# A change to a kernel

A Trainium2 kernel in raw Bass. Each change is traced through the code before it is run; then its result is given, and at the end why.

## The inputs

From the reference program:

~~~python
D_MODEL = 2048
BATCH = 1
SEQ = 256
DEPTH = 1
DEC_BATCH = 8
DEC_SEQ = 8
PAST_LEN = 1024
PAGE_SIZE = 128
HEAD_DIM = 64
RW_WIDTH = D_MODEL // 2
RW_HEADS = RW_WIDTH // HEAD_DIM
AT_WIDTH = D_MODEL - RW_WIDTH
AT_HEADS = AT_WIDTH // HEAD_DIM
MIX_WIDTH = RW_WIDTH + AT_WIDTH
DECAY_LORA = 64
ICLR_LORA = 64
GATE_LORA = 128
GN_EPS = 64e-5
IDX_HEADS = 16
IDX_DIM = 64
TOPK_MAX = 256
Q_BLOCK = 128
N_BUCKETS = 32
MAX_DISTANCE = 128
MEM_TOKENS = 256
X_HEADS = 4
X_HEAD_DIM = 128
X_WIDTH = X_HEADS * X_HEAD_DIM
N_GROUPS = 4
EXPERTS_PER_GROUP = 8
N_EXPERTS = N_GROUPS * EXPERTS_PER_GROUP
TOP_K_EXPERT = 2
D_EXPERT = 512
MOE_BLOCK = 64
NORM_EPS = 1e-6
RW_SPLITS = [RW_WIDTH, 2 * RW_WIDTH, 3 * RW_WIDTH, 3 * RW_WIDTH + DECAY_LORA, 3 * RW_WIDTH + DECAY_LORA + ICLR_LORA]
RW_PROJ = 3 * RW_WIDTH + DECAY_LORA + ICLR_LORA + GATE_LORA
AT_PROJ = 3 * AT_WIDTH + IDX_HEADS * IDX_DIM + IDX_DIM + IDX_HEADS
PROJ_WIDTH = RW_PROJ + AT_PROJ
~~~

The reference program's inputs, by name, type and shape:

~~~text
x_prompt: float32 [1, 256, 2048]
x_sample: float32 [8, 8, 2048]
mem_prompt: float32 [1, 256, 2048]
cache_k: float32 [1, 80, 128, 16, 64]
cache_v: float32 [1, 80, 128, 16, 64]
cache_idx_k: float32 [1, 80, 128, 64]
page_table: int32 [8, 8]
state_wkv: float32 [1, 8, 16, 64, 64]
state_shift: float32 [1, 8, 3328]
cache_mem_k: float32 [1, 8, 256, 4, 128]
cache_mem_v: float32 [1, 8, 256, 4, 128]
g_mix: float32 [1, 2048]
w_in: float32 [1, 2048, 7504]
mu_shift: float32 [1, 3328]
rw_w0: float32 [1, 1024]
rw_w2: float32 [1, 64, 1024]
rw_a0: float32 [1, 1024]
rw_a2: float32 [1, 64, 1024]
rw_g2: float32 [1, 128, 1024]
rw_kk: float32 [1, 1024]
rw_ka: float32 [1, 1024]
rw_rk: float32 [1, 16, 64]
rw_ln_g: float32 [1, 1024]
rw_ln_b: float32 [1, 1024]
w_out: float32 [1, 2048, 2048]
g_cross: float32 [1, 2048]
g_mem: float32 [1, 2048]
w_cq: float32 [1, 2048, 512]
w_ck: float32 [1, 2048, 512]
w_cv: float32 [1, 2048, 512]
w_co: float32 [1, 512, 2048]
g_ffn: float32 [1, 2048]
w_rg: float32 [1, 2048, 4]
b_rg: float32 [1, 4]
w_re: float32 [1, 2048, 32]
b_re: float32 [1, 32]
w_e1: float32 [1, 32, 2048, 512]
w_e3: float32 [1, 32, 2048, 512]
w_e2: float32 [1, 32, 512, 2048]
rel_bias: float32 [32, 16]
g_final: float32 [2048]
~~~

## The kernel

This version passes the check below. Parts that the changes do not touch are left out, as marked.

~~~python
import math
from contextlib import ExitStack
import numpy as np
import concourse.bass as bass
from concourse import mybir
F32 = mybir.dt.float32
I32 = mybir.dt.int32
ALU = mybir.AluOpType
ACT = mybir.ActivationFunctionType
AXX = mybir.AxisListType.X
P = 128
D = 2048
KT = D // P
SP_, SS = 256, 64
TOK = SP_ + SS
# ... lines 16 to 19 left out
HP = NH // 2
RWT = 26
# ... lines 22 to 26 left out
CH = 512
CP, CS = 16, 8
# ... lines 29 to 31 left out
XW, XH, MEM = 512, 4, 256
# ... lines 33 to 47 left out
def consts():
# ... lines 49 to 66 left out
    where, at, parts = {}, 0, []
    for n, a in cols:
        a = a.reshape(P, -1).astype(np.float32)
        where[n] = (at, a.shape[1])
        at += a.shape[1]
# ... lines 72 to 84 left out
    at, parts = 0, []
    for n, a in [("cn", cn), ("cns", pad(cns)), ("rep", pad(rep)), ("reph", reph), ("dqq", dqq), ("iota", p[:, None])]:
        a = a.reshape(P, -1).astype(np.float32)
        where[n] = (at, a.shape[1])
        at += a.shape[1]
        parts.append(a)
    out["c_dsa"] = np.ascontiguousarray(np.concatenate(parts, 1))
    at, parts = 0, []
    for n, a in [("ones", np.ones((P, P))), ("upto", p[:, None] <= p[None, :]), ("iota_slots", np.broadcast_to(np.arange(SLOTS), (P, SLOTS)))]:
        a = a.reshape(P, -1).astype(np.float32)
        where[n] = (at, a.shape[1])
        at += a.shape[1]
# ... lines 97 to 108 left out
def view(flat, at, *dims, rows=P):
    letters = "abcdef"[:len(dims)]
    z = flat[0:rows, at:at + math.prod(dims)]
    return z.rearrange(f"p ({' '.join(letters)}) -> p {' '.join(letters)}", **dict(zip(letters[1:], dims[1:]))) if len(dims) > 1 else z
def build(nc, I, O, C):
    st = ExitStack()
    with st:
        def keep(name, shape, dt=F32):
            return st.enter_context(nc.sbuf_tensor(name, shape, dt))
        sems = Semaphores(nc, st)
        sem, pool_dma_sem = sems.new, sems.of_pool_dma
        bank = [st.enter_context(nc.psum_tensor(f"bank{i}", [P, 512], F32)) for i in range(8)]
# ... lines 121 to 124 left out
        fr = keep("fr", [P, RWT, TOK])
        x1 = keep("x1", [P, 3, D])
        xf = x1[:, :, :].rearrange("p t d -> p (t d)")
        ph = (nc, pool_dma_sem, sem, bank, cm, cw, pcol, prm, fr)
        rev_d = nc.dram_tensor("rev_d", (NH, REV), F32, kind="Internal").ap()
        tp_d = nc.dram_tensor("tp_d", (NH, P, 3 * P), F32, kind="Internal").ap()
        bs_d = nc.dram_tensor("bs_d", (NH, T, KEYS), F32, kind="Internal").ap()
        ao_d = nc.dram_tensor("ao_d", (P, HP, TOK), F32, kind="Internal").ap()
        mkv_d = nc.dram_tensor("mkv_d", (2, P, 2, XW), F32, kind="Internal").ap()
        with ExitStack() as work_scope:
            work = work_scope.enter_context(nc.sbuf_tensor("work", [P, 16384], F32))
            wf = work[:, :]
# ... lines 137 to 143 stand in the diff
                     "pti": al("pti", [1, DB * NPG], I32), "nms": al("nms", [SS, KEYS]), "aos": al("aos", [P, HP, SS]), "ss": al("ss", [P, DB, RWT]), **A}
                S["ht"] = al("ht", [P, KT, TOK])
                wproj = al("w", [P, 2, KT, PCH])
                S.update(vtp=view(xf, 0, 2, AT), aop=view(xf, 2048, HP, SP_), ikw=view(xf, 5632, 3, 80), fa=view(wf, 0, ATT, TOK), ik2=view(wf, 10560, TOK),
                         iqs=view(wf, 10880, DB, HP, 2, T), wts=view(wf, 11904, 576), nm=view(wf, 12480, 2, SP_))
                S["ki"] = fr[:, 13:, :].rearrange("p n c -> p (n c)")[:, 0:DB * NPG * HD].rearrange("p (b n d) -> p b n d", b=DB, n=NPG)
                pj = Projection(sems, bank, wproj, S["ht"], S["fa"], fr, I["w_in"][0].rearrange("(kt p) n -> p kt n", p=P))
                project(ph, I, C, pj, rev_d, tp_d, bs_d, S)
                sems.clear()
                dsa_select(ph, I, O, pj, rev_d, tp_d, bs_d, S)
                sems.clear()
                dsa_prompt(ph, I, O, pj, tp_d, ao_d, S)
                sems.clear()
                sample_attention(ph, I, O, C, pj, bs_d, ao_d, S)
                sems.clear()
            with ExitStack() as tmp:
                al = lambda n, s, d=F32: tmp.enter_context(nc.sbuf_tensor(n, s, d))
                R = {"t": [al(f"t{i}", [P, HP, TOK])[:, :, :] for i in range(1, 7)] + [al("ar", [P, 2, HP, TOK])], **A}
# ... lines 162 to 170 stand in the diff
                S = {"mk": al("mk", [P, 2, XW]), "mv": al("mv", [P, 2, XW]), "mkt": al("mkt", [P, XH, MEM]), "qt": al("qt", [P, XH, TOK]),
                     "ckk": al("ckk", [P, 4, 2, XW]), **A}
                mix_out(ph, I, O, mkv_d, S)
                sems.clear()
                cross(ph, I, O, S)
                sems.clear()
        with ExitStack() as tmp:
            al = lambda n, s, d=F32: tmp.enter_context(nc.sbuf_tensor(n, s, d))
            S = {"x1": x1, "hn": al("hn", [P, 3, D]), "cmo": al("cmo", [P, CONSTS["c_moe"].shape[1]]), "c_moe": C["c_moe"],
                 "gates": al("gates", [P, 3, NE]), "slot": al("slot", [P, 3, NE]), "rounds": al("rounds", [P, 1], I32),
                 "gx": al("gx", [P, KT]), "w": al("wexp", [P, RING, 2, 4 * DE]), "s_w": [sems.lasting(f"wexp_in{i}") for i in range(RING)]}
            route(ph, I, S)
            sems.clear()
            experts(ph, I, S)
            sems.clear()
            finish(ph, I, O, S)
class Semaphores:
# ... lines 188 to 193 left out
    def lasting(self, name):
        return self.kept.enter_context(self.nc.semaphore(name))
# ... lines 196 to 212 left out
def norm_to_features(ph, tag, x, sizes, gain, ht, wait_x, tb, scratch, out=None, by_row=False):
    nc, pool_dma_sem, sem, bank, cm, cw, pcol, prm, fr = ph
# ... lines 215 to 235 left out
    def dve(v):
        for t, m in enumerate(sizes):
            v.wait_ge(ssq, t + 1)
            v.tensor_scalar(stats[:m, 1, t:t + 1], stats[:m, 0, t:t + 1], 1.0 / D, EPS, ALU.mult, ALU.add).then_inc(msq, 1)
# ... lines 240 to 242 left out
        for t, m in enumerate(sizes):
            for q in range(KT // 4):
                v.wait_ge(tpm, 4 * t + q + 1)
                v.tensor_tensor(ht[:, 4 * q:4 * q + 4, 128 * t:128 * t + m],
# ... lines 247 to 261 left out
PCH = 256
IQ0, K0, V0, Q0 = 1, 9, 17, 25
FILL_SELECT, FILL_PROMPT, FILL_PROMPT0 = KT * (ATT - K0), 112, 16
class Projection:
    def __init__(self, sems, bank, w, ht, fa, fr, win):
        self.bank, self.w, self.ht, self.win = bank, w, ht, win
        self.s_w = [sems.lasting("win0_in"), sems.lasting("win1_in")]
        self.made, self.taken = sems.lasting("f_made"), sems.lasting("f_taken")
# ... lines 270 to 281 left out
    def load(self, sp, upto):
        while self.sp_at < min(upto, len(self.cols)):
# ... lines 284 to 287 left out
            sp.dma_start(self.w[:, c % 2, :, 0:width], self.win[:, :, col:col + width]).then_inc(self.s_w[c % 2], 16)
            self.sp_at += 1
    def multiply(self, e, count):
        for _ in range(count):
# ... lines 292 to 294 left out
            if k == 0:
                e.wait_ge(self.s_w[c % 2], 16 * (c // 2 + 1))
# ... lines 297 to 310 left out
def project(ph, I, C, pj, rev_d, tp_d, bs_d, S):
    nc, pool_dma_sem, sem, bank, cm, cw, pcol, prm, fr = ph
    ht, ss, cd, pti, ki, ci = S["ht"], S["ss"], S["cd"], S["pti"], S["ki"], I["cache_idx_k"][0]
# ... lines 314 to 323 left out
    s_c, s_x, s_prin = sem("consts_in"), [sem(f"x_in{t}") for t in range(3)], (pool_dma_sem("params_in_pool"), sem("params_in_act"))
# ... lines 325 to 328 left out
    act_n, dve_n, pe_n, (tpr, nt) = norm_to_features(
        ph, "mix", x, [m for _, m in TILES], gain, ht, lambda e, t: e.wait_ge(s_x[t], 16), (6, 7), (junk, stats))
    def load_params(eng, names, s_):
        for name in names:
            r0, k = PRM[name]
            src = (I[name][0] if name != "rw_rk" else I[name][0].rearrange("h d -> (h d)")).rearrange("(r p) -> r p", p=P)
            eng.dma_start(prin[r0 % P:r0 % P + k, r0 // P, :], src).then_inc(s_, 16)
# ... lines 336 to 340 left out
    with nc.Block() as block:
        @block.sync
        def _(sp):
            for t, (t0, m) in enumerate(TILES):
                src = I["x_prompt"][0] if t < 2 else I["x_sample"].rearrange("b t d -> (b t) d")
                sp.dma_start(x[:m, t, :], src[t0 % SP_:t0 % SP_ + m, :]).then_inc(s_x[t], 16)
                if t == 0:
                    sp.dma_start(cm[:, :], C["c_main"]).then_inc(s_c, 16)
            src = I["state_shift"][0].rearrange("b (c p) -> (b c) p", p=P)
            for g in range(2):
                sp.dma_start(ssin[:, g, :], src[104 * g:104 * g + 104, :]).then_inc(s_ss, 16)
            params_in(sp)
            pj.load(sp, 2)
            sp.dma_start(bk, C["c_bkt"]).then_inc(s_bk, 16)
            sp.dma_start(rb[:, :], I["rel_bias"]).then_inc(s_bk, 16)
            sp.dma_start(cd[:, :], C["c_dsa"]).then_inc(s_cd, 16)
# ... lines 357 to 391 left out
        def _(e):
            e.wait_ge(s_c, 16)
# ... lines 394 to 416 left out
def load_recurrent_constants(sp, I, C, S):
    wf, s_lora = S["wf"], S["s_lora"]
    sp.dma_start(view(wf, LORA["w2a2"], NH * HD, rows=64), I["rw_w2"][0]).then_inc(s_lora, 16)
    sp.dma_start(wf[64:P, LORA["w2a2"]:LORA["w2a2"] + NH * HD], I["rw_a2"][0]).then_inc(s_lora, 16)
    sp.dma_start(view(wf, LORA["heads"], CONSTS["c_heads"].shape[1]), C["c_heads"]).then_inc(s_lora, 16)
    sp.dma_start(view(wf, MEMX, 2, D), I["mem_prompt"][0].rearrange("(t p) d -> p t d", p=P)).then_inc(S["s_memx"], 16)
    sp.dma_start(view(wf, LORA["g2"], NH * HD), I["rw_g2"][0]).then_inc(s_lora, 16)
def load_memory_weights(sp, I, S, c):
    dst = view((S["wf"], S["xf"])[c % 2], MEMW[c % 2], KT, PCH)
    src = I[("w_ck", "w_cv")[c // 2]][0].rearrange("(kt p) n -> p kt n", p=P)[:, :, PCH * (c % 2):PCH * (c % 2) + PCH]
    sp.dma_start(dst, src).then_inc(S["s_wm"][c % 2], 16)
def rwkv_prepare(ph, I, O, C, mkv_d, R):
    nc, pool_dma_sem, sem, bank, cm, cw, pcol, prm, fr = ph
    t1, t2, t3, t4, t5, t6, ar = R["t"]
    wf, s_lora, s_memx, s_wm = R["wf"], R["s_lora"], R["s_memx"], R["s_wm"]
# ... lines 432 to 443 left out
    ns_made, nr_root, nr_ready, nb_made, nb_read = [sem(n) for n in ("norm_sums", "norm_root", "norm_recip", "norm_spread", "norm_spread_read")]
# ... lines 445 to 451 left out
    with nc.Block() as block:
        @block.sync
        def _(sp):
# ... lines 455 to 458 left out
            for i, n in enumerate(("mk_p", "mv_p")):
                sp.wait_ge(mem_taken, 4 * i + 4)
                sp.dma_start(mkv_d[i], mkv[:, i, :, :]).then_inc(s_mkv, 16)
                for t in range(2):
                    sp.dma_start(O[n][0, 0].rearrange("s h d -> s (h d)")[P * t:P * t + P, :], mkv[:, i, t, :]).then_inc(s_mkv, 16)
            sp.wait_ge(s_mkv, 96)
        @block.vector
        def _(v):
# ... lines 467 to 473 left out
            for j in range(HP):
                v.wait_ge(nb_made, j + 1)
                v.tensor_tensor(t4[:, j, :], t4[:, j, :], bank[4 + j % 2][:, 0:TOK], ALU.mult).then_inc(nb_read, 1)
            v.wait_ge(mem_root, 2)
            v.reciprocal(rstd, root).then_inc(mem_rstd, 1)
            v.wait_ge(nb_read, HP)
# ... lines 480 to 506 left out
        def _(a):
            a.activation(fr[0:64, 24, :], fr[0:64, 24, :], ACT.Tanh).then_inc(squashed, 1)
            a.activation(fr[:, 25, :], fr[:, 25, :], ACT.Sigmoid).then_inc(squashed, 1)
# ... lines 510 to 533 left out
            for t in range(2):
                a.activation(root[:, t:t + 1], ssq[:, t:t + 1], ACT.Sqrt, scale=1.0 / D, bias=eps).then_inc(mem_root, 1)
# ... lines 536 to 548 left out
            for j in range(8):
                take(24 + j, fr[:, j, :], ACT.Copy)
# ... lines 551 to 553 left out
        def _(e):
            at = [0]
            def memory(count):
                for _ in range(count):
                    g, k = divmod(at[0], KT)
                    c, t = divmod(g, 2)
# ... lines 560 to 566 left out
                    at[0] += 1
# ... lines 568 to 578 left out
            for kind in ("decay", "iclr", "norm", "bonus", "gate"):
                if kind == "norm":
# ... lines 581 to 586 left out
                    for j in range(HP):
                        if j >= 2:
                            e.wait_ge(nb_read, j - 1)
                        e.matmul(bank[4 + j % 2][:, 0:TOK], hs.to_features(j), nr[:, :], start=True, stop=True).then_inc(nb_made, 1)
# ... lines 591 to 600 left out
                for j in range(8):
                    c = slice(j * P, (j + 1) * P)
                    lhs, rhs = {"decay": (w2a2[0:64, c], fr[0:64, 24, :]), "iclr": (w2a2[64:P, c], fr[64:P, 24, :]),
                                "bonus": (cw("bones"), t5[:, j, :]),
                                "gate": (g2[:, c], fr[:, 25, :])}[kind]
                    if n >= 4:
                        e.wait_ge(z_read, n - 3)
                    e.matmul(bank[n % 4][:, 0:TOK], lhs, rhs, start=True, stop=True).then_inc(z_made, 1)
# ... lines 609 to 615 stand in the diff
    kk, vv = fr[:, 8:16, :], fr[:, 16:24, :]
    with ExitStack() as tmp:
        al = lambda n, s, d=F32: tmp.enter_context(nc.sbuf_tensor(n, s, d))
        sta = al("sta", [P, 4, HD])
        ends = al("ends", [P, HP, 24])
    wf, xf = R["wf"], R["xf"]
    mts, nns, qys = view(wf, 0, 2, 4, 8, HD), view(wf, 4096, 2, 4, 8, HD), view(wf, 8192, 2, 2, 4, P)
    tm, ab, ak, a1 = view(wf, 10240, 2, 4, P), view(wf, 11264, 4, 2, P), view(wf, 12288, 4, 2, P), view(wf, 13312, 4, P)
    pw, xx = view(wf, 13824, 2, 2, 4, P), view(wf, 15872, 4, P)
    bx, vx, wx = view(xf, 0, 2, 8, P), view(xf, 2048, 2, 8, P), view(xf, 4096, 4, 8, HD)
    tms, bxs, vxs = view(wf, 10240, 4, 4, HD), view(xf, 0, 4, 8, HD), view(xf, 2048, 4, 8, HD)
# ... lines 627 to 632 left out
    tm_made, tm_read, ab_made, ab_read = sem("tm_made"), sem("tm_read"), sem("ab_made"), sem("ab_read")
    akv_made, x_begun, xm_made, x_added = sem("akv_made"), sem("x_begun"), sem("xm_made"), sem("x_added")
    sq_made, sq_read, bv_spread, w_spread = sem("sq_made"), sem("sq_read"), sem("bv_spread"), sem("w_spread")
    map_made, map_read, add_read, qy_read = sem("map_made"), sem("map_read"), sem("add_read"), sem("qy_read")
    qy_made, add_made = sem("qy_made"), sem("add_made")
# ... lines 638 to 648 left out
    GROUPS = [(hg, ti) for hg in range(2) for ti in (2, 0, 1)]
    NGR = len(GROUPS)
    EXPORTS = [(hg, b) for hg in range(2) for b in list(range(DB)) + [None]]
    def quads():
        k = 0
        for gi, (hg, ti) in enumerate(GROUPS):
            t0, m = TILES[ti]
            for q in range(1 if ti == 2 else 2):
                yield k, 2 * gi + q, gi, hg, ti, t0, m, q, 4 * hg + 2 * q
                k += 1
# ... lines 659 to 664 left out
    def parts(gi, place):
# ... lines 666 to 668 left out
        c, odd = divmod(place, 2)
# ... lines 670 to 680 left out
    with nc.Block() as block:
        @block.sync
        def _(sp):
            n = 0
            sp.wait_ge(ends_ready, 2)
            for hg in range(2):
                for b in range(DB):
                    if n >= 2:
# ... lines 689 to 694 stand in the diff
            def send(gi, places):
                for place in places:
                    for part, cg, c in parts(gi, place):
                        if part != "export":
                            continue
                        hg, b = EXPORTS[n[0]]
                        n[0] += 1
                        g.wait_ge(so_read, n[0])
                        dst = (O["wkv_p"][0, 0] if b is None else O["wkv_s"][0, b])[8 * hg:8 * hg + 8]
                        g.dma_start(dst.rearrange("h i j -> i h j"), so[:, (n[0] - 1) % 2, :, :].rearrange("i a (p j) -> i (a p) j", p=2)).then_inc(so_out[(n[0] - 1) % 2], 16)
            for k, f0, gi, hg, ti, t0, m, q, hp in quads():
# ... lines 706 to 722 left out
            send(NGR, range(16))
# ... lines 724 to 726 left out
        def _(a):
# ... lines 728 to 737 left out
            for k, f0, gi, hg, ti, t0, m, q, hp in quads():
                for p_ in range(2):
                    a.wait_ge(tm_made, 2 * k + p_ + 1)
                    if k:
                        a.wait_ge(qy_made, k)
# ... lines 743 to 762 left out
                for f in range(f0, f0 + (2 if ti == 2 else 1)):
# ... lines 764 to 766 left out
                    ins.then_inc(map_read, 1)
                for place in places(ti, q, 6) + places(ti, q, 7):
                    chain(gi, place)
            for place in range(16):
                chain(NGR, place)
        @block.vector
        def _(v):
# ... lines 774 to 778 left out
            def chain(gi, place):
                for part, cg, c in parts(gi, place):
                    hg, ti = GROUPS[cg]
                    t0, _ = TILES[ti]
                    C = CP if ti < 2 else CS
# ... lines 784 to 809 left out
                    v.tensor_tensor(yt[:, 4 * hg:4 * hg + 4, t0 + C * c:t0 + C * (c + 1)],
                                    bank[CHB][:, 0:4 * C].rearrange("p (a t) -> p a t", a=4),
                                    qys[:, buf, 1, :, C * c:C * (c + 1)], ALU.add).then_inc(y_read, 1)
                    n["ready"] += 1
                    v.wait_ge(st_ready, n["ready"])
            for k, f0, gi, hg, ti, t0, m, q, hp in quads():
                two = cw("ab16" if ti < 2 else "ab8").rearrange("s (a t) -> s a t", a=2)
                low = cw("lo16" if ti < 2 else "lo8")
                for i in range(2 if ti == 2 else 0):
                    v.wait_ge(ab_made, 6 * k + 2 * i + 2)
                    v.tensor_tensor((ab, ak)[i][:, :, :, 0:m], bank[2 + 2 * i][:, :].rearrange("s (h a t) -> s h a t", h=4, a=2),
                                    two.unsqueeze(1).to_broadcast([P, 4, 2, m]), ALU.mult).then_inc(ab_read, 2)
                if ti == 2:
                    v.wait_ge(ab_made, 6 * k + 6)
                    v.tensor_tensor(a1[:, :, 0:m], bank[6][:, 0:4 * m].rearrange("s (h t) -> s h t", h=4),
                                    low.unsqueeze(1).to_broadcast([P, 4, m]), ALU.mult).then_inc(ab_read, 2)
                for i in range(4 if ti < 2 else 0):
                    v.wait_ge(ab_made, 6 * k + i + 1)
# ... lines 828 to 831 left out
                for i in range(2 if ti < 2 else 0):
                    v.wait_ge(ab_made, 6 * k + 5 + i)
# ... lines 834 to 858 left out
                v.wait_ge(qy_made, k + 1)
# ... lines 860 to 870 left out
        def _(e):
            n = {"step": 0, "ready": 0, "load": 0, "export": 0}
            half = lambda z, h: z[HD * (h % 2):HD * (h % 2) + HD]
            def chain(gi, place):
                for part, cg, c in parts(gi, place):
                    hg, ti = GROUPS[cg]
                    C = CP if ti < 2 else CS
# ... lines 878 to 880 left out
                    if part == "step" and c == 0:
                        e.wait_ge(map_read, 2 * cg + 2)
# ... lines 883 to 910 left out
                    else:
                        src = stb if ti == 2 else sta
# ... lines 913 to 916 left out
            for k, f0, gi, hg, ti, t0, m, q, hp in quads():
# ... lines 918 to 930 left out
                if k:
                    e.wait_ge(map_read, f0)
                    e.wait_ge(add_read, f0)
                for i, src in enumerate((t4, kk)):
                    for h in range(4):
                        if ti < 2:
                            ins = e.matmul(bank[2 + 2 * i + h % 2][:, (h // 2) * 2 * m:(h // 2 + 1) * 2 * m], half(src[:, hp + h // 2, tok], h),
                                           half(ar[:, :, hp + h // 2, tok], h), start=True, stop=True)
                            if h >= 2:
                                ins.then_inc(ab_made, 1)
# ... lines 941 to 944 left out
                    if ti == 2:
                        ins.then_inc(ab_made, 2)
# ... lines 947 to 949 left out
                for h in range(4):
                    if ti < 2:
                        ins = e.matmul(bank[(6, 1)[h % 2]][:, (h // 2) * m:(h // 2 + 1) * m], half(ar[:, 0, hp + h // 2, tok], h),
                                       half(t4[:, hp + h // 2, tok], h), start=True, stop=True)
                        if h >= 2:
                            ins.then_inc(ab_made, 1)
# ... lines 956 to 959 left out
                if ti == 2:
                    ins.then_inc(ab_made, 2)
# ... lines 962 to 1012 left out
                else:
                    for b in range(2):
                        if b:
                            e.wait_ge(map_read, f0 + 1)
# ... lines 1017 to 1038 left out
                                out = half(bank[QYB][:, (2 * (i > 0) + h // 2) * m:(2 * (i > 0) + h // 2 + 1) * m], h)
                                ins = e.matmul(out, lhs, rhs[:, h, 1, 0:m], start=(i < 2), stop=(i != 1))
                            else:
                                out = bank[QYB][:, (4 * (i > 0) + h) * m:(4 * (i > 0) + h + 1) * m]
                                for r in (0, 1):
                                    ins = e.matmul(half(out, r), half(lhs, r), half(rhs[:, h, 1, 0:m], r), start=(i < 2), stop=(i != 1))
# ... lines 1045 to 1054 stand in the diff
        return e.matmul(out[:, :], fr[:, k, t0:t0 + m], w, start=start, stop=stop)
# ... lines 1056 to 1066 stand in the diff
    hs = HeadSums(heads)
    nr = R["al"]("gnroot", [NH, TOK])
    bc = lambda name: pcol(name)[:, 0:8].unsqueeze(2).to_broadcast([P, 8, TOK])
    with nc.Block() as block:
# ... lines 1071 to 1113 stand in the diff
                    e.wait_ge(nb_read, j - 2)
                e.matmul(bank[4 + j % 3][:, 0:TOK], hs.to_features(j), nr[:, :], start=True, stop=True).then_inc(nb_made, 1)
            attention_half(MIX_EARLY * (KT // 2) - at[0])
        @block.scalar
        def _(a):
            for n in range(8):
# ... lines 1120 to 1125 left out
        def _(v):
# ... lines 1127 to 1134 left out
            for j in range(8):
                v.wait_ge(nb_made, j + 1)
                v.tensor_tensor(t3[:, j, :], t3[:, j, :], bank[4 + j % 3][:, 0:TOK], ALU.mult).then_inc(nb_read, 1)
            v.wait_ge(nb_read, 8)
            d(v.tensor_tensor(t3, t3, bc("rw_ln_b"), ALU.add))
            d(v.tensor_tensor(t3, t3, t5, ALU.add))
            d(v.tensor_tensor(fr[:, 0:8, :], fr[:, 0:8, :], t3, ALU.mult))
def dsa_select(ph, I, O, pj, rev_d, tp_d, bs_d, S):
    nc, pool_dma_sem, sem, bank, cm, cw, pcol, prm, fr = ph
    fa, ik2, vtp, vts, ikw, nm, cd, iqs, wts, ki, nms = [S[n] for n in ("fa", "ik2", "vtp", "vts", "ikw", "nm", "cd", "iqs", "wts", "ki", "nms")]
    frf = fr[:, 0:13, :].rearrange("p n c -> p (n c)")
# ... lines 1146 to 1155 left out
    rl, acc, rln, wsc = view(S["xf"], 4096, 2, SP_), view(S["xf"], 4608, 2, SP_), view(S["xf"], 5120, DB, SS), view(S["xf"], 5872, 2, NH)
    sc, turns = view(S["wf"], 12992, KEYS, rows=SS), view(S["wf"], 14080, 2, KEYS)
# ... lines 1158 to 1171 left out
    with nc.Block() as block:
        @block.sync
        def _(sp):
# ... lines 1175 to 1177 left out
            for t, (t0, m) in enumerate(TILES):
                o_ = O["ik_p"][0, 0] if t < 2 else O["ik_s"][0].rearrange("b s d -> (b s) d")
# ... lines 1180 to 1186 left out
            for t, (t0, m) in enumerate(TILES):
                for i, n in enumerate("kv"):
                    sp.wait_ge(kt_read, 4 * t + 2 * i + 2)
                    o_ = (O[n + "_p"][0, 0].rearrange("s h d -> s (h d)") if t < 2 else O[n + "_s"][0].rearrange("b s h d -> (b s) (h d)"))
                    src = ktok[:m, t % 2, :] if n == "k" else vtp[:, t, :] if t < 2 else vts[:, :]
                    sp.dma_start(o_[t0 % SP_:t0 % SP_ + m, :], src).then_inc(s_kv[t], 16)
# ... lines 1193 to 1354 left out
def top_turn(v, d, r, sc, wk, m8, topk, nk, rows):
    src = sc if r == 0 else wk[:rows, (r - 1) % 2, 0:nk]
# ... lines 1357 to 1371 left out
def dsa_prompt(ph, I, O, pj, tp_d, ao_d, S):
    nc, pool_dma_sem, sem, bank, cm, cw, pcol, prm, fr = ph
# ... lines 1374 to 1394 left out
    with nc.Block() as block:
        @block.sync
        def _(sp):
            sp.wait_ge(S["s_rv"], 16 * (3 + DB))
            for n, (qt, hp) in enumerate(units):
# ... lines 1400 to 1402 left out
                src = tp_d[2 * hp:2 * hp + 2, :, P * (1 - qt):P * (1 - qt) + nk].rearrange("h p s -> p h s")
                sp.dma_start(bp[:, n % 2, :, 0:nk], src).then_inc(s_bp[n % 2], 16)
# ... lines 1405 to 1407 left out
            sp.dma_start(ao_d[:, :, 0:SP_], ao[:, :, :]).then_inc(S["s_aop"], 16)
# ... lines 1409 to 1484 left out
def sample_attention(ph, I, O, C, pj, bs_d, ao_d, S):
    nc, pool_dma_sem, sem, bank, cm, cw, pcol, prm, fr = ph
# ... lines 1487 to 1493 left out
    wf = S["wf"]
# ... lines 1495 to 1498 left out
    s_bs, s_ao, qs_zero = sem("sample_bias_in"), sem("attention_out"), sem("a_q_zero")
# ... lines 1500 to 1521 left out
    with nc.Block() as block:
        @block.sync
        def _(sp):
# ... lines 1525 to 1544 left out
            sp.dma_start(O["shift_p"][0, 0].rearrange("(c p) -> c p", p=P), shw[0:26, 0, :]).then_inc(s_sho, 16)
# ... lines 1546 to 1549 left out
            sp.dma_start(ao_d[:, :, SP_:], ao[:, :, :]).then_inc(s_ao, 16)
            sp.wait_ge(s_ao, 16)
# ... lines 1552 to 1681 left out
        def _(v):
# ... lines 1683 to 1692 left out
            def shift(g):
                c0, n = 2 * g, 2
                v.wait_ge(pj.taken, ATT + c0 + n)
                v.tensor_copy(sho[:, :, c0:c0 + n], fr[:, c0:c0 + n, SP_ - 1:TOK:8].rearrange("p c i -> p i c")).then_inc(sho_ready, 1)
                f, dd = fr[:, c0:c0 + n, :], diff[:, 0:n, :]
# ... lines 1698 to 1730 left out
def mix_out(ph, I, O, mkv_d, S):
    nc, pool_dma_sem, sem, bank, cm, cw, pcol, prm, fr = ph
    x1, mk, mv, mkt, qt_, ckk = S["x1"], S["mk"], S["mv"], S["mkt"], S["qt"], S["ckk"]
    with ExitStack() as tmp:
        al = lambda n, s, d=F32: tmp.enter_context(nc.sbuf_tensor(n, s, d))
        xn = al("xn", [P, 3, D])
        stats = al("stats2", [P, 10])
        ht = al("ht2", [P, KT, TOK])
        sh = al("sh", [SS, CH // 2])
    w = view(S["wf"], 0, 2, KT, CH)
    eps, ssq, root, rstd = stats[:, 0:1], stats[:, 1:4], stats[:, 4:7], stats[:, 7:10]
    s_mkv, s_w = sem("mkv_in"), [sem("wmix0_in"), sem("wmix1_in")]
    t_made, t_read, x_added = sem("mix_tiles"), sem("mix_read"), sem("x1_added")
    mt_made, mt_read, sh_done = sem("mk_turned"), sem("mk_taken"), sem("half_moved")
    n_eps, n_ssq, n_root, n_rstd, n_scaled, n_turned, n_kept = [sem("cross_" + n) for n in ("eps", "squares", "root", "recip", "scaled", "turned", "kept")]
    kt = lambda a: a.rearrange("(kt p) n -> p kt n", p=P)
    ckd = I["cache_mem_k"][0].rearrange("b (t p) h d -> b p t (h d)", p=P)
    with nc.Block() as block:
        @block.sync
        def _(sp):
            for i, dst in enumerate((mk, mv)):
# ... lines 1752 to 1764 stand in the diff
                a.wait_ge(mt_made, i + 1)
                a.activation(mkt[:, 2 * i:2 * i + 2, :], bank[4 + i][:, :].rearrange("p (h s) -> p h s", h=2), ACT.Copy).then_inc(mt_read, 1)
            a.wait_ge(n_eps, 1)
            for t, (t0, m) in enumerate(TILES):
                a.wait_ge(x_added, 10 + t)
                a.activation(xn[:m, t, :], x1[:m, t, :], ACT.Square, accum_out=ssq[:m, t:t + 1]).then_inc(n_ssq, 1)
                a.wait_ge(n_ssq, t + 1)
                a.activation(root[:m, t:t + 1], ssq[:m, t:t + 1], ACT.Sqrt, scale=1.0 / D, bias=eps[:m, :]).then_inc(n_root, 1)
                a.wait_ge(n_rstd, t + 1)
                a.activation(xn[:m, t, :], x1[:m, t, :], ACT.Copy, scale=rstd[:m, t:t + 1]).then_inc(n_scaled, 1)
            for j in range(XH):
# ... lines 1776 to 1778 left out
        def _(v):
            v.memset(eps, EPS).then_inc(n_eps, 1)
            v.wait_ge(S["s_x1"], 48)
            def keep(t):
                m = TILES[t][1]
                for q in range(KT // 4):
                    v.wait_ge(n_turned, 4 * t + q + 1)
                    v.tensor_tensor(ht[:, 4 * q:4 * q + 4, P * t:P * t + m], bank[4 + q % 3][:, 0:4 * m].rearrange("p (a m) -> p a m", a=4),
                                    pcol("g_cross")[:, 4 * q:4 * q + 4].unsqueeze(2).to_broadcast([P, 4, m]), ALU.mult).then_inc(n_kept, 1)
            for c in range(4):
                for t, (t0, m) in enumerate(TILES):
                    n = 3 * c + t
                    out = bank[MIX_BANK[n]]
                    v.wait_ge(t_made, n + 1)
                    if t == 2:
                        v.tensor_copy(sh[:, :], out[SS:2 * SS, 0:CH // 2]).then_inc(sh_done, 1)
                        xs = x1[:m, t, CH * c:CH * c + CH // 2]
                        v.tensor_tensor(xs, xs, out[:m, 0:CH // 2], ALU.add).then_inc(sh_done, 1)
                        v.wait_ge(sh_done, 2 * c + 2)
                        xs = x1[:m, t, CH * c + CH // 2:CH * c + CH]
                        v.tensor_tensor(xs, xs, sh[:, :], ALU.add).then_inc(x_added, 1)
                        v.wait_ge(x_added, n + 1)
                    else:
                        xs = x1[:m, t, CH * c:CH * c + CH]
# ... lines 1803 to 1811 left out
        def _(e):
# ... lines 1813 to 1825 left out
            for c in range(4):
                for t in range(3):
                    n = 3 * c + t
                    if n >= MIX_EARLY:
                        same = [i for i in range(n) if MIX_BANK[i] == MIX_BANK[n]]
                        e.wait_ge(x_added, same[-1] + 1)
                    if t == 0 and c >= 2:
                        e.wait_ge(s_w[c % 2], 16)
                    if t == 0 and c < 2:
# ... lines 1835 to 1841 stand in the diff
                        for i in range(2):
                            for h in (2 * i, 2 * i + 1):
                                for t_ in range(2):
                                    ins = e.transpose(bank[4 + i][:, (h % 2) * MEM + P * t_:(h % 2) * MEM + P * t_ + P], mk[:, t_, P * h:P * h + P], cw("ident"))
                            ins.then_inc(mt_made, 1)
            e.wait_ge(mt_read, 2)
            for t in range(3):
                turn(t)
            e.wait_ge(n_kept, 12)
            e.wait_ge(x_added, 12)
# ... lines 1852 to 1863 stand in the diff
        kts = al("kts", [P, 2, XH, MEM])
        qx = al("qx", [P, DB, XH * 40])
        lg = al("clg", [P, 4, 4, MEM])
        pt = al("cpt", [P, 2, 4, P])
        sm = al("csm", [P, 4, 3, 4])
    s_w, s_k, s_v = S["s_wco"], S["s_ck"], sem("cvv_in")
# ... lines 1870 to 1879 left out
    with nc.Block() as block:
# ... lines 1881 to 1886 left out
        def _(a):
            for b in range(4):
                a.dma_start(cvv[:, b, :, :], cvd[b]).then_inc(s_v, 16)
# ... lines 1890 to 1900 left out
            def take_out(n):
# ... lines 1902 to 1907 left out
                if u[0] == "p":
                    a.activation(ot[:, :, P * u[1]:P * u[1] + P], bank[6][:, :].rearrange("p (h q) -> p h q", h=XH), ACT.Copy).then_inc(o_read, 1)
                else:
                    g0 = SP_ + 32 * u[1]
                    a.activation(ot[:, :, g0:g0 + 32].rearrange("p h (b q) -> p b h q", q=T),
                                 bank[6][:, 0:P].rearrange("p (b h q) -> p b h q", b=4, h=XH), ACT.Copy).then_inc(o_read, 1)
                if n == 2:
                    for b in range(4, 8):
                        a.dma_start(cvv[:, b - 4, :, :], cvd[b]).then_inc(s_v, 16)
# ... lines 1917 to 1927 left out
        def _(e):
            def prompt_logits(n):
                tok = slice(P * n, P * n + P)
                for h in range(XH):
# ... lines 1932 to 1934 left out
            def sample_logits(n):
# ... lines 1936 to 1948 left out
                for b in range(4 * g, 4 * g + 4):
# ... lines 1950 to 1953 left out
                    for h in range(XH):
# ... lines 1955 to 1985 left out
            def x_out(t):
                t0, m = TILES[t]
                e.wait_ge(s_w, 16)
# ... lines 1989 to 2044 left out
def route(ph, I, S):
    nc, pool_dma_sem, sem, bank, cm, cw, pcol, prm, fr = ph
# ... lines 2047 to 2068 left out
    ht = flat[:, 0:KT * TOK].rearrange("p (k t) -> p k t", k=KT)
# ... lines 2070 to 2075 left out
    with nc.Block() as block:
        @block.sync
        def _(sp):
            sp.dma_start(gx[:, :], I["g_ffn"][0].rearrange("(p k) -> p k", p=P)).then_inc(s_gx, 16)
            sp.dma_start(cmo[:, :], S["c_moe"]).then_inc(s_in, 16)
            sp.dma_start(wr[:, :, 0:NG], I["w_rg"][0].rearrange("(p kt) n -> p kt n", p=P)).then_inc(s_in, 16)
            sp.dma_start(wr[:, :, NG:], I["w_re"][0].rearrange("(p kt) n -> p kt n", p=P)).then_inc(s_in, 16)
            sp.dma_start(x1[SS:P, 2, 0:D // 2], x1[0:SS, 2, D // 2:]).then_inc(s_half, 16)
# ... lines 2084 to 2160 left out
def load_expert_unit(sp, I, S, p, u, ahead=0):
    w, s_w = S["w"], S["s_w"]
    for a_ in range(2):
# ... lines 2164 to 2168 left out
        if u < 8:
            src = weights.rearrange("(g a) (p kt) n -> g p a kt n", a=2, p=P)
            src = src[0:1] if isinstance(p, int) else src[bass.DynSlice(p, 1)]
            src = src[:, :, a_, 4 * (u % 4):4 * (u % 4) + 4, :].squeeze(0)
            dst = w[:, u % RING, a_, :].rearrange("p (k n) -> p k n", k=4)
        else:
            src = weights.rearrange("(g a) (f p) n -> g p a f n", a=2, p=P)
            src = src[0:1] if isinstance(p, int) else src[bass.DynSlice(p, 1)]
            src = src[:, :, a_, u - 8, :].squeeze(0)
            dst = w[:, u % RING, a_, :]
        sp.dma_start(dst, src).then_inc(s_w[u % RING], 16)
def experts(ph, I, S):
    nc, pool_dma_sem, sem, bank, cm, cw, pcol, prm, fr = ph
    x1, hn, cmo, gates, slot, rounds = S["x1"], S["hn"], S["cmo"], S["gates"], S["slot"], S["rounds"]
    w, s_w = S["w"], S["s_w"]
# ... lines 2184 to 2204 left out
    with nc.Block() as block:
# ... lines 2206 to 2227 left out
        def quads(eng, rounds_, step):
            with eng.Fori(0, rounds_) as r:
                step(r, 0, 0, True, False)
                with eng.Fori(0, QUADS // 2 - 1) as i:
                    step(r, 2 * i + 1, 1, False, False)
                    step(r, 2 * i + 2, 0, False, False)
                step(r, QUADS - 1, 1, False, True)
# ... lines 2235 to 2281 left out
        def _(a):
# ... lines 2283 to 2285 left out
            def step(r, q, buf, first, last):
                for h in range(2):
# ... lines 2288 to 2295 left out
                    for c in range(4):
                        a.activation(ys[:, CH * c:CH * c + CH], bank[2 + c][:, :], ACT.Copy).then_inc(y_read, 1)
# ... lines 2298 to 2301 left out
        def _(e):
# ... lines 2303 to 2320 left out
            def hidden(g, buf, h, units):
                for u in units:
                    e.wait_ge(s_w[u % RING], 64 * g + 32 * (u // RING + 1))
# ... lines 2324 to 2342 left out
            def step(r, q, buf, first, last):
                for h in range(2):
# ... lines 2345 to 2370 left out
                    for f in range(4):
                        u = 8 + f
                        e.wait_ge(s_w[u % RING], 64 * g + 32 * (u // RING + 1))
# ... lines 2374 to 2386 left out
def finish(ph, I, O, S):
    nc, pool_dma_sem, sem, bank, cm, cw, pcol, prm, fr = ph
# ... lines 2389 to 2399 left out
    with nc.Block() as block:
        @block.sync
        def _(sp):
# ... lines 2403 to 2405 left out
            for t in range(2):
                sp.wait_ge(fo, t + 1)
                sp.dma_start(O["y_p"][0, P * t:P * t + P, :], x1[:, t, :]).then_inc(s_o, 16)
# ... lines 2409 to 2423 left out
        def _(v):
            for t in range(3):
# ... lines 2426 to 2432 left out
                v.tensor_scalar(st_[:, 1, t:t + 1], st_[:, 0, t:t + 1], 1.0 / D, EPS, ALU.mult, ALU.add).then_inc(ms, 1)
# ... lines 2434 to 2454 left out
    arrays, ins, cons, outs = {}, {}, {}, {}
# ... lines 2456 to 2458 left out
        ins[name] = nc.dram_tensor(f"in_{name}", a.shape, _mybir.dt.from_np(a.dtype), kind="ExternalInput").ap()
# ... lines 2460 to 2467 left out
~~~

## The check

Each version is built for the chip and then run in the instruction-level simulator with its race detector on. The run must end, and the outputs must be finite and agree with the reference within bounds. A version can fail by a data race, a semaphore race, a deadlock, NaN or inf, wrong values, a read of memory that it has not written, or a refusal by the build. The simulator fills memory that was never written with NaN and refuses most reads of bytes that still belong to an earlier tile.

## Change 1, to the kernel above

~~~diff
--- before.py
+++ after.py
@@ -137,7 +137,7 @@
             A = {"xf": xf, "wf": wf, "x1": x1, "s_rv": sems.lasting("bias_rows_out"), "s_aop": sems.lasting("prompt_attention_out"),
                  "s_lora": sems.lasting("lora_in"), "s_memx": sems.lasting("mem_in"), "s_wm": [sems.lasting(f"wmem{i}_in") for i in range(2)],
                  "s_wlow": [sems.lasting(f"wmix{i}_low_in") for i in range(2)], "s_whigh": [sems.lasting(f"wmix{i}_high_in") for i in range(2)],
-                 "s_x1": sems.lasting("x1_in"), "s_wco": sems.lasting("wco_in"), "s_ck": [sems.lasting(f"ckk_in{i}") for i in range(4)]}
+                 "s_x1": sems.lasting("x1_in"), "s_ao": sems.lasting("attention_in"), "s_wco": sems.lasting("wco_in"), "s_ck": [sems.lasting(f"ckk_in{i}") for i in range(4)]}
             with ExitStack() as tmp:
                 al = lambda n, s, d=F32: tmp.enter_context(nc.sbuf_tensor(n, s, d))
                 S = {"vts": al("vts", [SS, AT]), "cd": al("cd", [P, CONSTS["c_dsa"].shape[1]]), "qn": al("qn", [P, HP, SS]), "kn": al("kn", [P, HP, SS]),
@@ -162,9 +162,9 @@
                 R["al"] = al
                 rwkv_prepare(ph, I, O, C, mkv_d, R)
                 sems.clear()
-                rwkv_core(ph, I, O, R)
+                rwkv_core(ph, I, O, ao_d, R)
                 sems.clear()
-                rwkv_finish(ph, I, O, C, ao_d, R)
+                rwkv_finish(ph, I, O, C, R)
                 sems.clear()
             with ExitStack() as tmp:
                 al = lambda n, s, d=F32: tmp.enter_context(nc.sbuf_tensor(n, s, d))
@@ -609,7 +609,7 @@
                     n += 1
                     memory({"decay": 0, "iclr": 2, "bonus": 1, "gate": 1}[kind])
             memory(KT * 8 - at[0])
-def rwkv_core(ph, I, O, R):
+def rwkv_core(ph, I, O, ao_d, R):
     nc, pool_dma_sem, sem, bank, cm, cw, pcol, prm, fr = ph
     t1, t2, t3, t4, t5, t6, ar = R["t"]
     yt = t3
@@ -689,6 +689,11 @@
                         sp.wait_ge(si_turned, n - 1)
                     sp.dma_start(si[:, n % 2, :, :], I["state_wkv"][0, b, 8 * hg:8 * hg + 8].rearrange("h i j -> i h j")).then_inc(si_in[n % 2], 16)
                     n += 1
+            nq = len(list(quads()))
+            sp.wait_ge(ab_made, 6 * nq)
+            sp.dma_start(fr[:, 8:16, :], ao_d).then_inc(R["s_ao"], 16)
+            sp.wait_ge(qy_made, nq)
+            load_high_rows(sp, I, R, 0)
         @block.gpsimd
         def _(g):
             n = [0]
@@ -1045,10 +1050,28 @@
                 ins.then_inc(qy_made, 1)
                 for place in places(ti, q, 7):
                     chain(gi, place)
+            e.wait_ge(map_read, 2 * NGR)
             for place in range(16):
                 chain(NGR, place)
+                if place in (9, 11, 13):
+                    early_products(e, bank, fr, R, 2 * (place - 9), 4)
 MIX_EARLY = 5
+MIX_IN_CORE = 12
 MIX_BANK = [0, 1, 2, 3, 7, 1, 2, 3, 0, 1, 2, 3]
+def load_high_rows(sp, I, R, c):
+    src = I["w_out"][0].rearrange("(kt p) n -> p kt n", p=P)[:, KT // 2:, CH * c:CH * c + CH]
+    sp.dma_start(view(R["wf"], 0, 2, KT, CH)[:, 1 - c, KT // 2:, :], src).then_inc(R["s_whigh"][c], 16)
+def early_products(e, bank, fr, R, at, count):
+    w = view(R["wf"], 0, 2, KT, CH)
+    for i in range(at, at + count):
+        n, k = divmod(i, KT // 2)
+        k += KT // 2
+        c, t = divmod(n, 3)
+        if i == 0:
+            e.wait_ge(R["s_ao"], 16)
+        if k == KT // 2:
+            e.wait_ge(R["s_whigh"][c], 16)
+        mix_product(e, bank[MIX_BANK[n]], fr, w[:, 1 - c, k, :], k, t, k == KT // 2, False)
 def mix_product(e, out, fr, w, k, t, start, stop):
     t0, m = TILES[t]
     if t < 2:
@@ -1056,11 +1079,11 @@
     for a_ in range(2):
         ins = e.matmul(out[SS * a_:SS * a_ + SS, 0:CH // 2], fr[:, k, SP_:], w[:, CH // 2 * a_:CH // 2 * (a_ + 1)], start=start, stop=stop)
     return ins
-def rwkv_finish(ph, I, O, C, ao_d, R):
+def rwkv_finish(ph, I, O, C, R):
     nc, pool_dma_sem, sem, bank, cm, cw, pcol, prm, fr = ph
     t1, t2, t3, t4, t5, t6, ar = R["t"]
     s_made, s_read, sq, fch, fdone = sem("gn_sums"), sem("gn_read"), sem("gn_squares"), sem("gn_chain"), sem("gn_sqrt")
-    s_c, s_ao, nb_made, nb_read = sem("gn_consts_in"), sem("attention_in"), sem("gn_spread"), sem("gn_spread_read")
+    s_c, nb_made, nb_read = sem("gn_consts_in"), sem("gn_spread"), sem("gn_spread_read")
     epsb = R["al"]("gneps", [P, 1])
     heads = view(t6.rearrange("p a b -> p (a b)"), 0, CONSTS["c_heads"].shape[1])
     w = view(R["wf"], 0, 2, KT, CH)
@@ -1071,43 +1094,31 @@
         @block.sync
         def _(sp):
             sp.dma_start(heads[:, :], C["c_heads"]).then_inc(s_c, 16)
-            sp.dma_start(fr[:, 8:16, :], ao_d).then_inc(s_ao, 16)
-            for c in range(2):
-                src = I["w_out"][0].rearrange("(kt p) n -> p kt n", p=P)[:, :, CH * c:CH * c + CH]
-                sp.dma_start(w[:, c, KT // 2:, :], src[:, KT // 2:, :]).then_inc(R["s_whigh"][c], 16)
+            load_high_rows(sp, I, R, 1)
             for t, (t0, m) in enumerate(TILES):
                 src = I["x_prompt"][0] if t < 2 else I["x_sample"].rearrange("b t d -> (b t) d")
                 sp.dma_start(R["x1"][:m, t, :], src[t0 % SP_:t0 % SP_ + m, :]).then_inc(R["s_x1"], 16)
             for c in range(2):
                 src = I["w_out"][0].rearrange("(kt p) n -> p kt n", p=P)[:, :, CH * c:CH * c + CH]
-                sp.dma_start(w[:, c, 0:KT // 2, :], src[:, 0:KT // 2, :]).then_inc(R["s_wlow"][c], 16)
-            sp.wait_ge(s_ao, 16)
+                sp.dma_start(w[:, 1 - c, 0:KT // 2, :], src[:, 0:KT // 2, :]).then_inc(R["s_wlow"][c], 16)
         @block.tensor
         def _(e):
-            at = [0]
+            at = [MIX_IN_CORE]
             def attention_half(count):
-                for _ in range(count):
-                    n, k = divmod(at[0], KT // 2)
-                    k += KT // 2
-                    c, t = divmod(n, 3)
-                    if at[0] == 0:
-                        e.wait_ge(s_ao, 16)
-                    if k == KT // 2:
-                        e.wait_ge(R["s_whigh"][c], 16)
-                    mix_product(e, bank[MIX_BANK[n]], fr, w[:, c, k, :], k, t, k == KT // 2, False)
-                    at[0] += 1
+                early_products(e, bank, fr, R, at[0], count)
+                at[0] += count
             for j in range(8):
                 if j >= 3:
                     e.wait_ge(s_read, j - 2)
                 e.matmul(bank[4 + j % 3][:, 0:TOK], cw("bones"), t3[:, j, :], start=True, stop=True).then_inc(s_made, 1)
-            attention_half(14)
+            attention_half(8)
             e.wait_ge(s_read, 8)
             e.wait_ge(sq, 1)
             e.wait_ge(s_c, 16)
             for j in range(8):
                 ins = e.matmul(bank[4][0:NH, 0:TOK], hs.to_heads(j), t1[:, j, :], start=(j == 0), stop=(j == 7))
             ins.then_inc(s_made, 1)
-            attention_half(8)
+            attention_half(6)
             e.wait_ge(sq, 2)
             for j in range(8):
                 if j >= 3:
@@ -1752,13 +1763,13 @@
                 sp.dma_start(dst[:, :, :], mkv_d[i]).then_inc(s_mkv, 16)
             for c in (2, 3):
                 sp.wait_ge(t_made, 3 * c - 3)
-                sp.dma_start(w[:, c % 2, :, :], kt(I["w_out"][0])[:, :, CH * c:CH * c + CH]).then_inc(s_w[c % 2], 16)
+                sp.dma_start(w[:, 1 - c % 2, :, :], kt(I["w_out"][0])[:, :, CH * c:CH * c + CH]).then_inc(s_w[c % 2], 16)
             sp.wait_ge(t_made, 9)
-            sp.dma_start(w[:, 0, :, :], kt(I["w_cq"][0])).then_inc(s_w[0], 16)
+            sp.dma_start(w[:, 1, :, :], kt(I["w_cq"][0])).then_inc(s_w[0], 16)
             for b in range(4):
                 sp.dma_start(ckk[:, b, :, :], ckd[b]).then_inc(S["s_ck"][b], 16)
             sp.wait_ge(t_made, 12)
-            sp.dma_start(view(S["wf"], 8192, XH, D), I["w_co"][0].rearrange("(h p) n -> p h n", p=P)).then_inc(S["s_wco"], 16)
+            sp.dma_start(view(S["wf"], 0, XH, D), I["w_co"][0].rearrange("(h p) n -> p h n", p=P)).then_inc(S["s_wco"], 16)
         @block.scalar
         def _(a):
             for i in range(2):
@@ -1835,7 +1846,7 @@
                         e.wait_ge(S["s_wlow"][c], 16)
                     ks = range(KT // 2) if n < MIX_EARLY else range(KT)
                     for k in ks:
-                        ins = mix_product(e, bank[MIX_BANK[n]], fr, w[:, c % 2, k, :], k, t, n >= MIX_EARLY and k == 0, k == ks[-1])
+                        ins = mix_product(e, bank[MIX_BANK[n]], fr, w[:, 1 - c % 2, k, :], k, t, n >= MIX_EARLY and k == 0, k == ks[-1])
                     ins.then_inc(t_made, 1)
                     if n == 6:
                         e.wait_ge(s_mkv, 32)
@@ -1852,12 +1863,12 @@
             e.wait_ge(s_w[0], 32)
             for j in range(XH):
                 for k in range(KT):
-                    ins = e.matmul(bank[j][:, 0:TOK], w[:, 0, k, P * j:P * j + P], ht[:, k, :], start=(k == 0), stop=(k == KT - 1))
+                    ins = e.matmul(bank[j][:, 0:TOK], w[:, 1, k, P * j:P * j + P], ht[:, k, :], start=(k == 0), stop=(k == KT - 1))
                 ins.then_inc(t_made, 1)
 def cross(ph, I, O, S):
     nc, pool_dma_sem, sem, bank, cm, cw, pcol, prm, fr = ph
     x1, mk, mv, mkt, qt_, ckk = S["x1"], S["mk"], S["mv"], S["mkt"], S["qt"], S["ckk"]
-    cvv, wco = view(S["wf"], 0, 4, 2, XW), view(S["wf"], 8192, XH, D)
+    cvv, wco = view(S["wf"], 8192, 4, 2, XW), view(S["wf"], 0, XH, D)
     with ExitStack() as tmp:
         al = lambda n, s, d=F32: tmp.enter_context(nc.sbuf_tensor(n, s, d))
         ot = al("ot", [P, XH, TOK])
~~~

### Trace

1. Hunks in diff order.
- `A` gains lasting semaphore `s_ao`, named "attention_in".
- `ao_d` moves from the `rwkv_finish` arguments to those of `rwkv_core`.
- Core sync queue: after the state loads, wait `ab_made` 6*nq, DMA `ao_d` into `fr[:, 8:16, :]`, wait `qy_made` nq, then `load_high_rows(0)` into `wf`.
- Core PE: wait `map_read` 2*NGR; `early_products` after places 9, 11 and 13 (banks 0 and 1).
- New helpers; weight chunk c now lives in slot 1-c.
- `rwkv_finish`: `ao_d` load, its semaphore and its closing wait removed; only chunk 1's high rows are loaded; product counts 14/8 become 8/6, starting at 12.
- `mix_out`: slots swapped for chunks 2 and 3, `w_cq` to slot 1, `w_co` to offset 0.
- `cross`: `cvv` to 8192, `wco` to 0.

2. Names. `R` is built with `**A`, so `R["s_ao"]`, `R["s_whigh"]` and `R["wf"]` exist in core. The local `s_ao` of finish is gone, so the semaphore name "attention_in" is created once. `sample_attention` has its own local `s_ao`, "attention_out". The helpers are module functions and exist when `build` runs. `quads()` is a generator; `list(quads())` makes a fresh one.

3. Counts. Each `hg` gives 1+2+2 quads, so nq = 10. `ab_made` per quad: for ti<2, h=2 and h=3 give 2 for each of two sources plus 2 for the last product, which is 6; for ti=2, 2+2+2 = 6. The target 60 is reached exactly. `qy_made` is one per quad, so 10. `map_read`: two per ti=2 quad and one per other quad gives 4 per group, hmm-free check: a ti=2 group has one quad, so 2; a ti<2 group has two quads, so 2. Six groups give 12 = 2*NGR.

4. Can the new PE wait for 12 deadlock? ACT's last `map_read` precedes its `chain` calls for places 6 and 7 of that quad and all of `chain(NGR, ...)`. It needs only PE work issued before the new wait. PE's first step of the last group already has `e.wait_ge(map_read, 2 * cg + 2)` with cg=5, which is 12. The added wait merely comes somewhat earlier.

5. Can the sync queue stall? Its 16 state loads wait, from the third on, on `si_turned`, which earlier groups raise; the last loads belong to `hg`=1, ti=2, before the final quad. PE then waits for `s_ao` and `s_whigh[0]`, whose DMAs depend on `ab_made` 60 and `qy_made` 10, both raised before the final chain. No cycle.

6. Does the `ao_d` DMA overwrite keys still wanted? `kk = fr[:, 8:16, :]` is read in `for i, src in enumerate((t4, kk))`, whose matmuls precede the quad's sixth `ab_made`. The Trainium skill's TensorE page says matmuls start and complete in program order, so 60 also covers earlier PE reads. Whether an omitted line reads `kk` later cannot be seen; printed chain operands are maps, `qys` and states. The source `ao_d` was fully written by the end of `sample_attention` (`sp.wait_ge(s_ao, 16)` for samples); the wait on `s_aop` is in omitted lines, but finish's printed sync block never had one, so it did not move.

7. Does the weight DMA hit live scratch? Slot 1, rows 8 to 15 of 512 floats: 8192+4096 = 12288 up to 16384. That covers `ak` (12288), `a1` (13312), `pw` (13824 to 15872) and `xx` (to 16384). The final chain uses `mts` 0..4096, `nns` 4096..8192, `qys` 8192..10240, all below. This explains the slot swap: slot 0's high rows would have hit `nns`. The covered scratch feeds the quad's products, the last of which raises `qy_made`; after it DVE fills `qys` from PSUM. `tms` ends at 11264. Disjoint.

8. Banks. Products 0..7 have n=0, bank 0, k=8..15; 8..11 have n=1, bank 1, k=8..11. Bank 1 was used by the `(6, 1)` products, read by DVE under `ab_read` before the quad's later work. Maps and additions live in banks that the next quad reuses behind `map_read` and `add_read`. At place 9 the chain has run past its first steps; DVE's addition and `qys` writes precede, in DVE's queue, its own `chain(NGR, ...)` parts, on which later PE steps depend through the state hand-off. The values of `CHB` and `QYB`, and the export bank, are left out. Is bank 0 or 1 the chain's bank? The printed lines do not settle it, so it stays the open risk.

9. Accumulation flags: `start` only at k=8, later k false. In finish the walk resumes at 12: 12..19 (n=1 k 12..15, n=2 k 8..11), 20..25 (n=2 rest, n=3 k 8, 9), then 40-26 = 14. Product 24 is n=3, k=8, and waits `s_whigh[1]`. Finish's own sums use banks 4 to 6, so the bits in 0 and 1 persist. `s_ao` is waited for at i=0 in core by the same engine, which replaces both removed waits.

10. Finish loads: chunk 1 high into slot 0, 4096..8192, after core's block; low rows of chunk 0 into 8192..12288 and of chunk 1 into 0..4096. No overlap with the landed 12288..16384.

11. `mix_out`: chunk 2 goes to slot 1 after `t_made` 3 (chunk 0 read), chunk 3 to slot 0 after 6, `w_cq` to slot 1 after 9, `w_co` to 0..8192 after 12, when chunk 3 is finished. PE reads `1 - c % 2` and, for `w_cq`, slot 1: consistent. `cvv` is 4*2*512 = 4096 floats at 8192..12288, over spent `w_cq` and clear of `wco`, which `cross` reads at 0. Every printed user moved together.

12. Weighing. No fault follows from the printed lines. The riskiest access is early products writing banks 0 and 1 inside the chain, closed in part by `e.wait_ge(map_read, 2 * NGR)` and the late place 9; the hidden bank constants leave a residue, which would show as a race or wrong sums. Next is `load_high_rows`, closed by `sp.wait_ge(qy_made, nq)`. The forecast is a pass.

Verdict before the run: it passes the check (chance of passing: 77 in 100).

### Result

The version passed the check. It also gave the right result on a Trainium2 chip.

## Why change 1 passed

A near version failed with a data race:

~~~text
RaceCondition: Single-core race (core 0)
WRITE(work) without proper synchronization with prior op WRITE(work) that updates wco_in to 16, but this WRITE only waited on wco_in >= 0. Both are SDMA packets (numbered per (queue, engine) ring, over the whole run, in the order their producers registered them): prior is packets on HWDGE queue of SP (qSPDynamicHW) engines 0,1,2,3,4,5,6,7,8,9,10,11,12,13,14,15 (#261 on engine 0); current is packets on HWDGE queue of Activation (qActDynamicHW) engines 0,1,2,3,4,5,6,7,8,9,10,11,12,13,14,15 (#6 on engine 0): different DMA queues, and nothing but a waited semaphore orders packets across queues. Re [cut]
[cut]
~~~

From that version to this one:

~~~diff
--- before.py
+++ after.py
@@ -1869,5 +1869,5 @@
     nc, pool_dma_sem, sem, bank, cm, cw, pcol, prm, fr = ph
     x1, mk, mv, mkt, qt_, ckk = S["x1"], S["mk"], S["mv"], S["mkt"], S["qt"], S["ckk"]
-    cvv, wco = view(S["wf"], 0, 4, 2, XW), view(S["wf"], 0, XH, D)
+    cvv, wco = view(S["wf"], 8192, 4, 2, XW), view(S["wf"], 0, XH, D)
     with ExitStack() as tmp:
         al = lambda n, s, d=F32: tmp.enter_context(nc.sbuf_tensor(n, s, d))
~~~

The place most easily broken is the end of `mix_out`. There SP starts `sp.dma_start(view(S["wf"], 0, XH, D), ...)` on `s_wco`. No printed line of `mix_out` waits for it; the printed wait is PE's `e.wait_ge(s_w, 16)` in `x_out`, inside `cross`, where `s_w` is `S["s_wco"]`. So the load may still be in flight when ACT begins `cross` with `a.dma_start(cvv[:, b, :, :], cvd[b])`, which has no printed wait on `s_wco`.

The line that keeps this right is `cvv, wco = view(S["wf"], 8192, 4, 2, XW), view(S["wf"], 0, XH, D)`. `wco` takes floats 0 to 8192 and `cvv` takes 8192 to 12288, over `w_cq`, whose matmuls belong to the earlier `mix_out`.

The near version left `cvv` at 0, so its 4096 floats lay inside `wco`. The message names the SP write that raises `wco_in` and a write from ACT's queue that waited only for `wco_in >= 0`; the latter is a `cvv` load, for the one line that differs moves only `cvv`, and the race is gone with it. In the kernel before the change the regions were also disjoint, the other way round: `cvv` at 0, `wco` at 8192.

The rule, from the message, is that only a waited semaphore orders packets across queues. The Trainium skill's DMA page likewise says that nothing orders DMAs across the 16 engines.

The trace in hindsight. Step 11 decided it: it puts `cvv` at 8192..12288, "clear of `wco`". It did not say that the `wco` load is still in flight then, and step 12 ranked two other accesses as riskiest.

Step 3 is false where it says "gives 4 per group": both a ti=2 group (one quad, 2) and a ti<2 group (two quads, 1 each) give 2, as the step itself then says, and 6 * 2 = 12 stands.

Step 8 rested on the left-out `CHB`, `QYB` and export bank, step 6 on unseen readers of `kk`, and step 5 on unseen `si_turned` increments. The pass found no fault there in the simulator, and the chip gave the right result in its run.

To carry over. When a change swaps buffer halves, list every view of the shared buffer, those in the next phase included, and check each new offset against loads that are started earlier and waited for only later, above all when another queue issues the second write.
